# A change to a kernel

A Trainium2 kernel in Tile for eight cores. Each change is traced through the code before it is run; then its result is given, and at the end why.

## The inputs

From the reference program:

~~~python
D_MODEL = 1024
BATCH = 1
SEQ = 1024
DEPTH = 1
HGRN_WIDTH = D_MODEL
HGRN_HEADS = 8
HGRN_EXPAND = HGRN_WIDTH // HGRN_HEADS
HGRN_HEAD_V = HGRN_WIDTH // HGRN_HEADS
HGRN_FDIM = HGRN_HEADS * HGRN_EXPAND
GLA_HEADS = 4
GLA_KEY = D_MODEL // 2
GLA_VAL = D_MODEL
GLA_HEAD_K = GLA_KEY // GLA_HEADS
GLA_HEAD_V = GLA_VAL // GLA_HEADS
GLA_GATE_RANK = 16
GLA_GATE_TAU = 16.0
N_BRANCH = 2
CHUNK = 64
EPS = 1e-6
F_FLOOR = 1e-20
IN_SPLITS = (HGRN_FDIM, HGRN_FDIM, HGRN_WIDTH, HGRN_WIDTH,
             GLA_KEY, GLA_KEY, GLA_VAL, GLA_VAL,
             GLA_GATE_RANK,
             N_BRANCH * D_MODEL)
D_IN = sum(IN_SPLITS)
IN_OFFSETS = tuple(int(v) for v in np.cumsum(IN_SPLITS)[:-1])
kernel_name = "hybrid_hgrn2_gla_adaln"
_drawn_inputs = setup_float32
def setup_float32(seed: int = 0) -> dict:
    key = jax.random.key(0)
    ks = jax.random.split(key, 16)
    f32 = jnp.float32
    nrm = lambda k, shape, s: jax.random.normal(k, shape, f32) * s
    return {
        "x": nrm(ks[0], (BATCH, SEQ, D_MODEL), 1.0),
        "c": nrm(ks[1], (BATCH, D_MODEL), 1.0),
        "ada_w": nrm(ks[2], (DEPTH, D_MODEL, 3 * D_MODEL), 0.5 * D_MODEL ** -0.5),
        "ada_b": nrm(ks[3], (DEPTH, 3 * D_MODEL), 0.01),
        "norm_w": 1.0 + nrm(ks[4], (DEPTH, D_MODEL), 0.02),
        "w_in": nrm(ks[5], (DEPTH, D_MODEL, D_IN), D_MODEL ** -0.5),
        "hgrn_lb_logits": nrm(ks[6], (DEPTH, HGRN_FDIM), 0.5),
        "hgrn_norm_w": 1.0 + nrm(ks[7], (DEPTH, HGRN_WIDTH), 0.02),
        "gla_alpha_w": nrm(ks[8], (DEPTH, GLA_GATE_RANK, GLA_KEY), GLA_GATE_RANK ** -0.5),
        "gla_alpha_b": nrm(ks[9], (DEPTH, GLA_KEY), 0.1),
        "gla_norm_w": 1.0 + nrm(ks[10], (DEPTH, GLA_HEAD_V), 0.02),
        "w_branch": nrm(ks[11], (DEPTH, N_BRANCH, HGRN_WIDTH, D_MODEL), HGRN_WIDTH ** -0.5),
        "w_out": nrm(ks[12], (DEPTH, D_MODEL, D_MODEL), D_MODEL ** -0.5),
        "final_norm_w": 1.0 + nrm(ks[13], (D_MODEL,), 0.02),
    }
def setup_float32(seed=0):
    import zlib
    import numpy as np
    out = dict(_drawn_inputs(seed))
    spreads = {}
    factors = {'ada_b': 8.0,
     'norm_w': 8.0,
     'hgrn_norm_w': 8.0,
     'gla_alpha_b': 8.0,
     'gla_norm_w': 8.0,
     'final_norm_w': 2.741}
    for name, (base, spread) in spreads.items():
        noise = np.random.default_rng([zlib.crc32(name.encode()), seed]).standard_normal(out[name].shape)
        drawn = base * np.exp(spread * noise) if base else spread * noise
        out[name] = __import__('jax').numpy.asarray(drawn.astype(out[name].dtype))
    for name, factor in factors.items():
        out[name] = (out[name] * factor).astype(out[name].dtype)
    return out
def setup_inputs():
    return {k: jnp.asarray(v).astype(jnp.bfloat16) for k, v in setup_float32(0).items()}
~~~

## The kernel

This version passes the check below. Parts that the changes do not touch are left out, as marked.

~~~python
import numpy as np
import ml_dtypes
import concourse.bass as bass
from concourse import mybir
A = mybir.AluOpType
F = mybir.ActivationFunctionType
BF = mybir.dt.bfloat16
F32 = mybir.dt.float32
U16 = mybir.dt.uint16
I32 = mybir.dt.int32
EPS = 1e-6
F_FLOOR = 1e-20
# ... lines 13 to 32 left out
def kernel(tc, ins, outs):
# ... lines 34 to 37 left out
    ident_np = np.eye(128, dtype=np.float32).astype(ml_dtypes.bfloat16)
    s = np.arange(128)[:, None] % 32
    t = np.arange(32)[None, :]
    masks = []
    for n in MASKED:
        m = (s // (2 * n) == t // (2 * n)) & (s % (2 * n) < n) & (t % (2 * n) >= n)
        masks.append(np.broadcast_to(m[:, None, :], (128, 4, 32)))
    masks_np = np.ascontiguousarray(np.stack(masks, 1)).astype(np.uint16)
    dmask_np = np.ascontiguousarray(
        np.broadcast_to((s == t)[:, None, :], (128, 4, 32))
    ).astype(np.float32).astype(ml_dtypes.bfloat16)
    pair_np = (np.arange(128)[:, None] % 64 == np.arange(128)[None, :] % 64).astype(np.float32)
    ident_d = nc.inline_tensor(ident_np, name="c_ident")
    masks_d = nc.inline_tensor(masks_np, name="c_masks")
    dmask_d = nc.inline_tensor(dmask_np, name="c_dmask")
    pair_d = nc.inline_tensor(pair_np, name="c_pair")
    with (
        tc.manual_schedule(engines={mybir.EngineType.SP, mybir.EngineType.Activation, mybir.EngineType.Pool}),
        tc.sbuf_pool(name="c", bufs=1) as cp,
        tc.sbuf_pool(name="w", bufs=2) as wp,
        tc.sbuf_pool(name="ov", bufs=1) as ovp,
        tc.psum_pool(name="mm", bufs=4) as mmp,
        tc.psum_pool(name="at", bufs=4) as atp,
    ):
        pid = nc.sync.partition_id()
        head = nc.sync.snap(pid >> 1)
        def ov(shape, name, kb):
            return ovp.tile(shape, BF, name=name, offset=kb * 1024)
        def after(dma, ins_, cls=mybir.DependencyClass.Sync):
            tc.add_manual_dep(
                dma.ins, ins_.ins.name, mybir.DependencyInfo(cls, mybir.DependencyReason.DATA), reason="order"
            )
        cvec = cp.tile([128, 8], BF, name="cvec")
        nc.sync.dma_start(out=cvec[:], in_=ins["c"][0].rearrange("(p k) -> p k", k=8))
        adab = cp.tile([128, 3], BF, name="adab")
        nc.gpsimd.dma_start(out=adab[:], in_=ins["ada_b"][0].rearrange("(j p) -> p j", p=128))
        ident = cp.tile([128, 128], BF, name="ident")
        nc.gpsimd.dma_start(out=ident[:], in_=ident_d[:])
        normw = cp.tile([128, 8], BF, name="normw")
        nc.gpsimd.dma_start(out=normw[:], in_=ins["norm_w"][0].rearrange("(k p) -> p k", p=128))
        alpha_b = cp.tile([128, 1], BF, name="alpha_b")
        nc.gpsimd.dma_start(out=alpha_b[:], in_=ins["gla_alpha_b"][0].rearrange("(p o) -> p o", o=1))
        hnw = cp.tile([128, 1], BF, name="hnw")
        nc.gpsimd.dma_start(out=hnw[:], in_=ins["hgrn_norm_w"][0].rearrange("(p o) -> p o", o=1))
        gnw = cp.tile([128, 1], BF, name="gnw")
        nc.gpsimd.dma_start(out=gnw[:], in_=ins["gla_norm_w"][0].rearrange("(p o) -> p o", o=1))
        w_in_v = w_in.rearrange("(k p) d -> p k d", p=128)
        xv = x.rearrange("(j p) d -> j p d", p=128)
        xt = []
        def load_x(j):
            xj = ov([128, 1024], f"x{j}", 16 + 2 * j)
            xt.append(xj)
            return nc.sync.dma_start(out=xj[:], in_=xv[j])
        def load_w(name, col, kb):
            wt = ov([128, 8, 128], "w_" + name, kb)
            return wt, nc.sync.dma_start(out=wt[:], in_=w_in_v[:, :, bass.ds(col, 128)])
        for j in range(4):
            load_x(j)
        ada = ov([128, 8, 384], "ada", 32)
        nc.sync.dma_start(out=ada[:], in_=ins["ada_w"][0].rearrange("(p k) n -> p k n", k=8))
        for j in range(4, 8):
            load_x(j)
        ones = cp.tile([128, 128], BF, name="ones")
        nc.vector.memset(ones[:], 1.0)
        zeros = cp.tile([128, 128], BF, name="zeros")
        nc.vector.memset(zeros[:], 0.0)
        c128 = cp.tile([128, 1], BF, name="c128")
        nc.vector.memset(c128[:], 1.0 / 128)
        eps = cp.tile([128, 1], F32, name="eps")
        nc.vector.memset(eps[:], EPS)
        w_ga = cp.tile([128, 8, 32], BF, name="w_ga")
        nc.vector.memset(w_ga[:], 0.0)
        alpha_w = cp.tile([128, 128], BF, name="alpha_w")
        nc.vector.memset(alpha_w[:], 0.0)
        mod = cp.tile([128, 8, 3], F32, name="mod")
        rcvs = {
            (br, h): cp.tile([128, 8, 2, 64], BF, name=f"rcv{br}{h}") for br in range(2) for h in range(2)
        }
        exch = tc.collective(
            replica_groups=GROUPS, shared_outs=[mod[:]] + [t[:] for t in rcvs.values()], sems=5
# ... lines 118 to 127 stand in the diff
                nc.gpsimd.memset(asb[i][:], 0.0),
            ):
                pass
        csg = cp.tile([128, 8], F32, name="csg")
        nc.scalar.activation(csg[:], cvec[:], F.Sigmoid)
        csil = cp.tile([128, 8], BF, name="csil")
        nc.vector.tensor_tensor(out=csil[:], in0=csg[:], in1=cvec[:], op=A.mult)
        mps = mmp.tile([128, 512], F32, name="mps", tag="mm")
        for j in range(3):
            for k in range(8):
                nc.tensor.matmul(
                    mps[:, j : j + 1], lhsT=ada[:, k, 128 * j : 128 * j + 128], rhs=csil[:, k : k + 1],
                    start=(k == 0), stop=(k == 7),
                )
        mymod = cp.tile([128, 3], F32, name="mymod")
        mm_i = nc.vector.tensor_tensor(out=mymod[:], in0=mps[:, 0:3], in1=adab[:], op=A.add)
        inc = cc.remote_dma_broadcast_einops(mod[:], mymod[:], remote_sem=cc.sems[4], repeat="R p f -> S p R f")
        cc.wait_inc(cc.sems[4], inc, acquire=[mod[:]])
        w_hf, d0 = load_w("hf", 1024 + pid * 128, 0)
        after(d0, mm_i)
        w_hq, _ = load_w("hq", pid * 128, 2)
        nc.sync.dma_start(out=w_ga[:, :, 0:16], in_=w_in_v[:, :, 7168:7184])
        def late_dma(**kw):
            after(nc.gpsimd.dma_start(**kw), mm_i)
        for g in range(4):
            late_dma(out=alpha_w[32 * g : 32 * g + 16, :], in_=ins["gla_alpha_w"][0])
        masks_t = cp.tile([128, 5, 4, 32], U16, name="masks_t")
        late_dma(out=masks_t[:], in_=masks_d[:])
        dmask = cp.tile([128, 4, 32], BF, name="dmask")
        late_dma(out=dmask[:], in_=dmask_d[:])
        w_v = ov([128, 8, 256], "w_v", 4)
        nc.sync.dma_start(out=w_v[:, :, 0:128], in_=w_in_v[:, :, bass.ds(2048 + pid * 128, 128)])
        nc.sync.dma_start(out=w_v[:, :, 128:256], in_=w_in_v[:, :, bass.ds(5120 + pid * 128, 128)])
        w_gk, _ = load_w("gk", 4608 + head * 128, 8)
        w_gq, _ = load_w("gq", 4096 + head * 128, 10)
        w_hz, _ = load_w("hz", 3072 + pid * 128, 12)
        w_gz, _ = load_w("gz", 6144 + pid * 128, 14)
        pair = cp.tile([128, 128], F32, name="pair")
        late_dma(out=pair[:], in_=pair_d[:])
        fnw = cp.tile([128, 512], BF, name="fnw")
        fw = ins["final_norm_w"]
        for hh in range(2):
            late_dma(
# ... lines 171 to 202 stand in the diff
        modv = mod[:].rearrange("p a b -> p (a b)")
        def norm(h):
            for jj in range(4):
                j = 4 * h + jj
                if jj % 2 == 0:
                    sq = ov([128, 1024], f"sqa{j}", 38)
# ... lines 209 to 215 stand in the diff
            sl = slice(4 * h, 4 * h + 4)
            rsqrt(rx[:, sl], ssx[:, sl], 4, 1.0 / 1024)
            for jj in range(4):
                j = 4 * h + jj
                nc.vector.tensor_scalar(
                    out=xt[j][:], in0=xt[j][:], scalar1=rx[:, j : j + 1], scalar2=None, op0=A.mult
                )
        def transp(h):
            for k2 in range(4):
                tp = atp.tile([128, 2, 512], BF, name="tp", tag="at")
                for kk in range(2):
                    k = 2 * k2 + kk
                    for jj in range(4):
                        nc.tensor.transpose(
                            tp[:, kk, 128 * jj : 128 * jj + 128], xt[4 * h + jj][:, 128 * k : 128 * k + 128], ident[:]
                        )
                for kk in range(2):
                    k = 2 * k2 + kk
                    dst = hT[:, k, 512 * h : 512 * h + 512]
                    if kk == 0:
                        nc.vector.tensor_scalar(
                            out=dst, in0=tp[:, kk], scalar1=gsc[:, k : k + 1], scalar2=shf[:, k : k + 1],
                            op0=A.mult, op1=A.add,
                        )
                    else:
                        nc.scalar.activation(
                            dst, tp[:, kk], F.Identity, scale=gsc[:, k : k + 1], bias=shf[:, k : k + 1]
                        )
        with tc.manual_schedule(engines={mybir.EngineType.DVE}):
            norm(0)
            nc.vector.scalar_tensor_tensor(
                out=gsc[:], in0=modv[:, 8:16], scalar=1.0, in1=normw[:], op0=A.add, op1=A.mult
            )
            nc.vector.tensor_copy(out=shf[:], in_=modv[:, 0:8])
            transp(0)
            norm(1)
        def proj(wt, h):
            ps = mmp.tile([128, 512], F32, name="pj", tag="mm")
            for k in range(8):
                nc.tensor.matmul(
                    ps[:], lhsT=wt[:, k, :], rhs=hT[:, k, 512 * h : 512 * h + 512],
                    start=(k == 0), stop=(k == 7),
                )
            return ps
        def ct(ps):
            return ps[:].rearrange("p (c t) -> p c t", c=4)
        def tcv(ap):
# ... lines 263 to 270 stand in the diff
            nc.vector.tensor_scalar(
# ... lines 272 to 281 stand in the diff
            for h in range(2):
                gps = atp.tile([128, 512], F32, name="gaps", tag="at")
                for kk in range(2):
                    for g in range(4):
                        k = 2 * g + kk
                        nc.tensor.matmul(
                            gps[32 * g : 32 * g + 32, :], lhsT=w_ga[:, k, :], rhs=hT[:, k, 512 * h : 512 * h + 512],
                            start=(kk == 0), stop=(kk == 1), skip_group_check=True,
                        )
                ga = wp.tile([128, 512], BF, name="ga", tag="sg")
# ... lines 292 to 298 stand in the diff
                nc.scalar.activation(tot[:, 0:128, :], tot[:, 0:128, :], F.Exp, scale=-1.0 / 16.0)
# ... lines 300 to 309 stand in the diff
            for jj in range(2):
                ps = mmp.tile([128, 2, 256], F32, name="vps", tag="mm")
                for b in range(2):
                    tb = 4 * h + 2 * jj + b
                    for k in range(8):
                        nc.tensor.matmul(
                            ps[:, b, :], lhsT=hT[:, k, 128 * tb : 128 * tb + 128], rhs=w_v[:, k, :],
                            start=(k == 0), stop=(k == 7), skip_group_check=True,
                        )
                tb = 4 * h + 2 * jj
# ... lines 320 to 334 stand in the diff
                src = tot[:, o0 : o0 + nb, :].rearrange("p (b two) c -> p b two c", two=2)
                nc.vector.tensor_tensor(
# ... lines 337 to 347 stand in the diff
                qn = wp.tile([128, 128, 4], BF, name=f"q{2*n}", tag=f"q{2*n}")
                kn = wp.tile([128, 128, 4], BF, name=f"k{2*n}", tag=f"k{2*n}")
                hb = nb if pool_heavy else nb // 2
                for eng, src, dst, tt, b0, b1 in (
                    (nc.gpsimd, ks[n], kn, tk, 0, hb),
                    (nc.vector, ks[n], kn, tk, hb, nb),
                    (nc.vector, qs[n], qn, tq, 0, nb),
# ... lines 355 to 361 stand in the diff
                        in1=mul.unsqueeze(2).to_broadcast([128, b1 - b0, n, 4]),
                        op=A.mult,
                    )
                qs[2 * n], ks[2 * n] = qn, kn
            return dict(tot=tot, q0=q0, k1=k1, qs=qs, ks=ks)
        def att_b(br, h, st):
            q0, k1, qs, ks = st["q0"], st["k1"], st["qs"], st["ks"]
            sc0 = atp.tile([128, 4, 4, 32], F32, name="sc0", tag="at")
            sc1 = atp.tile([128, 3, 4, 32], F32, name="sc1", tag="at")
            plan = [(q0, k1, sc0, 0), (qs[1], ks[1], sc0, 1), (qs[2], ks[2], sc0, 2), (qs[4], ks[4], sc0, 3),
                    (qs[8], ks[8], sc1, 0), (qs[16], ks[16], sc1, 1)]
            for q, k, ps, idx in plan:
                for c in range(4):
                    for i in range(4):
                        nc.tensor.matmul(
                            ps[32 * i : 32 * i + 32, idx, c, :],
                            lhsT=k[:, 32 * i : 32 * i + 32, c], rhs=q[:, 32 * i : 32 * i + 32, c],
                            start=True, stop=True, skip_group_check=True,
                        )
            for c in range(4):
                for i in (0, 2):
                    nc.tensor.matmul(
                        sc1[32 * i : 32 * i + 32, 2, c, :],
                        lhsT=ks[32][:, 32 * i : 32 * i + 32, c], rhs=qs[32][:, 32 * i + 32 : 32 * i + 64, c],
                        start=True, stop=True, skip_group_check=True,
                    )
            sc2 = atp.tile([128, 4, 64], F32, name="sc2", tag="at")
            for c in range(4):
                nc.tensor.matmul(
                    sc2[0:64, c, :], lhsT=ks[64][:, 0:64, c], rhs=qs[64][:, 64:128, c],
                    start=True, stop=True, skip_group_check=True,
                )
            d = wp.tile([128, 4, 32], BF, name="dg", tag="dg")
# ... lines 395 to 401 stand in the diff
                )
            for i in (0, 2):
                nc.scalar.activation(
                    a[32 * i : 32 * i + 32, :, 32 * i + 32 : 32 * i + 64], sc1[32 * i : 32 * i + 32, 2], F.Copy
                )
            nc.scalar.activation(a[0:64, :, 64:128], sc2[0:64], F.Copy)
            ktp = atp.tile([128, 4, 128], BF, name="ktp", tag="at")
# ... lines 409 to 418 stand in the diff
            for c in range(nu):
                nc.tensor.matmul(
                    u[:, c, :], lhsT=kt[:, c, :], rhs=V[:, 4 * h + c, vs], start=True, stop=True, skip_group_check=True
                )
            sbf = []
            cur = S.get(br)
            if cur is not None:
                sb = wp.tile([128, 128], BF, name="sb", tag=f"sb{br}", bufs=4)
                nc.scalar.activation(sb[:], cur[:], F.Copy)
                sbf.append(sb)
            else:
                sbf.append(None)
            for c in range(nu):
                nxt = wp.tile([128, 128], F32, name="S", tag=f"S{br}", bufs=2)
                if cur is None:
                    nc.vector.tensor_copy(out=nxt[:], in_=u[:, c, :])
                else:
                    nc.vector.scalar_tensor_tensor(
                        out=nxt[:], in0=cur[:], scalar=tot[:, 254, c : c + 1], in1=u[:, c, :], op0=A.mult, op1=A.add
                    )
                cur = nxt
                if c < 3:
                    sb = wp.tile([128, 128], BF, name="sb", tag=f"sb{br}", bufs=4)
                    nc.scalar.activation(sb[:], cur[:], F.Copy)
                    sbf.append(sb)
            S[br] = cur
            o = atp.tile([128, 4, 128], F32, name="o", tag="at")
            for c in range(4):
                nc.tensor.matmul(
                    o[:, c, :], lhsT=V[:, 4 * h + c, vs], rhs=a[:, c, :], start=True, stop=(sbf[c] is None),
                    skip_group_check=True,
                )
                if sbf[c] is not None:
                    nc.tensor.matmul(
                        o[:, c, :], lhsT=sbf[c][:], rhs=qs[128][:, :, c], start=False, stop=True,
                        skip_group_check=True,
                    )
            ov_ = o[:].rearrange("p c t -> p (c t)")
            pay = wp.tile([128, 8, 2, 64], BF, name="pay", tag="pay")
            o2 = wp.tile([128, 512], BF, name="o2", tag="o2")
# ... lines 459 to 467 stand in the diff
            rs = cc.sems[2 * br + h]
            inc = cc.remote_dma_broadcast_einops(
                rcv[:].rearrange("p r f j -> p r (f j)"), pay[:].rearrange("p s f j -> p s (f j)"),
                remote_sem=rs, rearrange="R p S f -> S p R f",
            )
# ... lines 473 to 485 stand in the diff
        nalpha = cp.tile([128, 1], F32, name="nalpha")
        nc.gpsimd.tensor_scalar(out=nalpha[:], in0=alpha_b[:], scalar1=-1.0, scalar2=None, op0=A.mult)
        nwf = cp.tile([128, 2], F32, name="nwf")
        nc.gpsimd.tensor_copy(out=nwf[:, 0:1], in_=hnw[:])
        nc.gpsimd.tensor_copy(out=nwf[:, 1:2], in_=gnw[:])
# ... lines 491 to 497 stand in the diff
            xs = x[bass.ds(h * 512 + pid * 64, 64), :]
            for hh in range(2):
                nc.sync.dma_start(out=xo[64 * hh : 64 * hh + 64, :], in_=xs[:, 512 * hh : 512 * hh + 512])
            xown.append(xo)
        mgs = cp.tile([128, 2, 2, 512], BF, name="mgs")
        w_mg = []
        for q in range(4):
            wt = ov([128, 8, 512], f"w_mg{q}", 16 + 8 * q)
            for k2 in range(2):
                nc.sync.dma_start(
                    out=wt[:, 4 * k2 : 4 * k2 + 4],
                    in_=w_in_v[:, 4 * k2 : 4 * k2 + 4, 7184 + 512 * q : 7184 + 512 * q + 512],
                )
            w_mg.append(wt)
        totg = gla_dec()
        q0, k1 = gla_qk(0)
        vproj(0)
        att_b(0, 0, stH0)
        stG0 = att_a(1, 0, totg[0], q0, k1, True)
        szh0 = zgate(w_hz, 0, 0)
        szg0 = zgate(w_gz, 0, 1)
        rH0 = att_c(0, 0, stH0, szh0)
        q0, k1 = gla_qk(1)
        att_b(1, 0, stG0)
        stG1 = att_a(1, 1, totg[1], q0, k1, True)
        vproj(1)
        rG0 = att_c(1, 0, stG0, szg0)
        hin1 = hgrn_in(1)
        stH1 = att_a(0, 1, *hin1, False)
        att_b(1, 1, stG1)
        szg1 = zgate(w_gz, 1, 1)
        szh1 = zgate(w_hz, 1, 0)
        rG1 = att_c(1, 1, stG1, szg1)
        wo = ov([128, 8, 1024], "wo", 0)
        for k2 in range(4):
            nc.sync.dma_start(
# ... lines 534 to 541 stand in the diff
                nc.tensor.matmul(
                    gps[:, 128 * b : 128 * b + 128],
                    lhsT=gatc[:, 4 * hh + b : 4 * hh + b + 1].to_broadcast([128, 128]), rhs=ident[:],
# ... lines 545 to 552 stand in the diff
                for hh in range(2):
                    nc.tensor.matmul(
                        ps[64 * hh : 64 * hh + 64, :], lhsT=lhs(k), rhs=rhs(k, hh),
                        start=(k == 0), stop=(k == 7), skip_group_check=True,
                    )
            return ps
# ... lines 559 to 574 stand in the diff
            return m
        def rs_h(rcv):
            ps = mmp.tile([128, 512], F32, name="shp", tag="mm")
            for q in range(8):
                for hh in range(2):
                    nc.tensor.matmul(
                        ps[64 * hh : 64 * hh + 64, 0:1], lhsT=rcv[:, q, 1, :], rhs=c128[:],
                        start=(q == 0), stop=(q == 7), skip_group_check=True,
                    )
            rr = wp.tile([128, 1], F32, name="rrh", tag="rrh")
            rsqrt(rr[:], ps[:, 0:1], 1, 1.0 / 1024)
            return rr
        def tail_h(h, rcv, m1, rr):
            tps = mmp.tile([128, 4, 128], F32, name="tps", tag="mm")
            nc.tensor.matmul(
                tps[:].rearrange("p b t -> p (b t)"), lhsT=zeros[:], rhs=m1[:], start=True, stop=False,
                skip_group_check=True,
            )
            for b in range(4):
                nc.tensor.matmul(
                    tps[:, b, :], lhsT=m1[:, 128 * b : 128 * b + 128], rhs=ident[:],
                    start=False, stop=False, skip_group_check=True,
                )
            ops = mmp.tile([128, 512], F32, name="ops", tag="mm")
            nc.tensor.matmul(ops[:], lhsT=ident[:], rhs=xown[h][:], start=True, stop=False, skip_group_check=True)
            ps = branch(0, lambda k: rcv[:, k, 0, :])
            m0 = wp.tile([128, 512], BF, name="mg0", tag="mg0", bufs=1)
            mt = wp.tile([128, 4, 128], BF, name="mt", tag="mt", bufs=1)
            for half in range(2):
                sl = slice(256 * half, 256 * half + 256)
                nc.vector.scalar_tensor_tensor(
                    out=m0[:, sl], in0=ps[:, sl], scalar=rr[:], in1=mgs[:, 0, h, sl], op0=A.mult, op1=A.mult
                )
            for b in range(4):
                nc.tensor.matmul(
                    tps[:, b, :], lhsT=m0[:, 128 * b : 128 * b + 128], rhs=ident[:],
                    start=False, stop=True, skip_group_check=True,
                )
            nc.vector.tensor_copy(out=mt[:, 0:2], in_=tps[:, 0:2])
            nc.scalar.activation(mt[:, 2:4], tps[:, 2:4], F.Copy)
            for b in range(4):
                for kh in range(2):
                    for hh in range(2):
                        nc.tensor.matmul(
                            ops[64 * hh : 64 * hh + 64, :], lhsT=mt[:, b, 64 * kh : 64 * kh + 64],
                            rhs=wo[:, 4 * kh + b, 512 * hh : 512 * hh + 512],
                            start=False, stop=(b == 3 and kh == 1), skip_group_check=True,
                        )
            sq = wp.tile([128, 512], BF, name="sqf", tag="o2")
            sf = wp.tile([128, 1], F32, name="sf", tag="sf")
            nc.scalar.activation(sq[:], ops[:], F.Square, accum_out=sf[:])
            sps = mmp.tile([128, 512], F32, name="sps", tag="mm")
            nc.tensor.matmul(sps[:, 0:1], lhsT=pair[:], rhs=sf[:], start=True, stop=True)
            rf = wp.tile([128, 1], F32, name="rf", tag="rf")
            rsqrt(rf[:], sps[:, 0:1], 1, 1.0 / 1024)
            y = wp.tile([128, 512], BF, name="yf", tag="sg")
            nc.vector.scalar_tensor_tensor(
                out=y[:], in0=ops[:], scalar=rf[:], in1=fnw[:], op0=A.mult, op1=A.mult
            )
            inc = fc.remote_dma_broadcast_einops(fin[:, h], y[:], remote_sem=fc.sems[h], repeat="R p f -> S p R f")
            fc.wait_inc(fc.sems[h], inc, acquire=[fin[:, h]])
# ... lines 636 to 642 stand in the diff
        mg(0, 0)
# ... lines 644 to 656 stand in the diff
~~~

## The check

Each version is built for the chip and then run in the instruction-level simulator with its race detector on. The run must end, and the outputs must be finite and agree with the reference within bounds. A version can fail by a data race, a semaphore race, a deadlock, NaN or inf, wrong values, a read of memory that it has not written, or a refusal by the build. The simulator fills memory that was never written with NaN and refuses most reads of bytes that still belong to an earlier tile. Tile gives a tile its slot at its first write; tiles of one tag take their slots in the order in which the code first writes them, while other ready work may be reordered; a deadlock over slots is found when the kernel is built.

## Change 1, to the kernel above

~~~diff
--- before.py
+++ after.py
@@ -118,10 +118,10 @@
         )
         cc = exch.__enter__()
         NPAIR = 127
-        tq = [cp.tile([128, NPAIR, 2, 4], BF, name=f"tq{i}") for i in range(2)]
-        tk = [cp.tile([128, NPAIR, 2, 4], BF, name=f"tk{i}") for i in range(2)]
-        asb = [cp.tile([128, 4, 128], BF, name=f"asb{i}") for i in range(2)]
-        for i in range(2):
+        tq = [cp.tile([128, NPAIR, 2, 4], BF, name=f"tq{i}") for i in range(3)]
+        tk = [cp.tile([128, NPAIR, 2, 4], BF, name=f"tk{i}") for i in range(3)]
+        asb = [cp.tile([128, 4, 128], BF, name=f"asb{i}") for i in range(3)]
+        for i in range(3):
             for j in (
                 nc.gpsimd.memset(tq[i][:, :, 0, :], 1.0),
                 nc.gpsimd.memset(tk[i][:, :, 1, :], 1.0),
@@ -171,32 +171,33 @@
                 out=fnw[64 * hh : 64 * hh + 64, :],
                 in_=fw[512 * hh : 512 * hh + 512].unsqueeze(0).to_broadcast([64, 512]),
             )
-        wb = cp.tile([128, 2, 8, 1024], BF, name="wb")
+        wb = [None, cp.tile([128, 8, 1024], BF, name="wb1")]
         def load_wb(br):
             for k2 in range(4):
                 nc.sync.dma_start(
-                    out=wb[:, br, 2 * k2 : 2 * k2 + 2],
+                    out=wb[br][:, 2 * k2 : 2 * k2 + 2],
                     in_=ins["w_branch"][0, br].rearrange("(k p) d -> p k d", p=128)[:, 2 * k2 : 2 * k2 + 2],
                 )
         load_wb(1)
-        def rsqrt(dst, src, n, inv):
+        def rsqrt(dst, src, n, inv, eng=None):
+            eng = eng or nc.vector
             v = wp.tile([128, n], F32, name="nwv", tag=f"nwv{n}", bufs=1)
-            nc.vector.tensor_scalar(out=v[:], in0=src, scalar1=inv, scalar2=EPS, op0=A.mult, op1=A.add)
+            eng.tensor_scalar(out=v[:], in0=src, scalar1=inv, scalar2=EPS, op0=A.mult, op1=A.add)
             yi = wp.tile([128, n], I32, name="nwy", tag=f"nwy{n}", bufs=1)
-            nc.vector.tensor_scalar(
+            eng.tensor_scalar(
                 out=yi[:], in0=v[:].bitcast(I32), scalar1=-0.5, scalar2=float(0x5F3759DF), op0=A.mult, op1=A.add
             )
             y = yi[:].bitcast(F32)
             a = wp.tile([128, n], F32, name="nwa", tag=f"nwa{n}", bufs=1)
             for it in range(2):
-                nc.vector.tensor_tensor(out=a[:], in0=y, in1=y, op=A.mult)
-                nc.vector.scalar_tensor_tensor(out=a[:], in0=a[:], scalar=-0.5, in1=v[:], op0=A.mult, op1=A.mult)
-                nc.vector.scalar_tensor_tensor(
+                eng.tensor_tensor(out=a[:], in0=y, in1=y, op=A.mult)
+                eng.scalar_tensor_tensor(out=a[:], in0=a[:], scalar=-0.5, in1=v[:], op0=A.mult, op1=A.mult)
+                eng.scalar_tensor_tensor(
                     out=(dst if it == 1 else y), in0=a[:], scalar=1.5, in1=y, op0=A.add, op1=A.mult
                 )
         ssx = cp.tile([128, 8], F32, name="ssx")
         rx = cp.tile([128, 8], F32, name="rx")
-        hT = cp.tile([128, 8, 1024], BF, name="hT")
+        hT = ov([128, 8, 1024], "hT", 48)
         gsc = cp.tile([128, 8], F32, name="gsc")
         shf = cp.tile([128, 8], F32, name="shf")
         gatc = cp.tile([128, 8], BF, name="gatc")
@@ -209,7 +210,7 @@
                     nc.scalar.activation(sq[:], xt[j][:], F.Square, accum_out=ssx[:, j : j + 1])
                 else:
                     sq = ov([128, 1024], f"sqd{j}", 40)
-                    nc.vector.scalar_tensor_tensor(
+                    (nc.vector if h == 0 else nc.gpsimd).scalar_tensor_tensor(
                         out=sq[:], in0=xt[j][:], scalar=1.0, in1=xt[j][:], op0=A.mult, op1=A.mult,
                         accum_out=ssx[:, j : j + 1],
                     )
@@ -263,8 +264,8 @@
             return ap.rearrange("p t c -> p c t")
         V = cp.tile([128, 8, 256], BF, name="V")
         def hgrn_in(h):
-            tot = wp.tile([128, 256, 4], F32, name="toth", tag="tot", bufs=3)
-            k1 = wp.tile([128, 128, 4], BF, name="k1h", tag="k1", bufs=3)
+            tot = wp.tile([128, 256, 4], F32, name="toth", tag="tot", bufs=4)
+            k1 = wp.tile([128, 128, 4], BF, name="k1h", tag="k1", bufs=4)
             ps = proj(w_hf, h)
             nc.scalar.activation(tcv(tot[:, 0:128, :]), ct(ps), F.Sigmoid)
             nc.scalar.activation(tcv(k1[:]), ct(ps), F.Sigmoid, scale=-1.0)
@@ -272,10 +273,8 @@
                 out=tot[:, 0:128, :], in0=tot[:, 0:128, :], scalar1=F_FLOOR, scalar2=None, op0=A.max
             )
             ps = proj(w_hq, h)
-            sg = wp.tile([128, 512], BF, name="sg", tag="sg")
-            nc.scalar.activation(sg[:], ps[:], F.Sigmoid)
-            q0 = wp.tile([128, 128, 4], BF, name="q0h", tag="q0", bufs=3)
-            nc.vector.tensor_tensor(out=tcv(q0[:]), in0=ct(ps), in1=sg[:].rearrange("p (c t) -> p c t", c=4), op=A.mult)
+            q0 = wp.tile([128, 128, 4], BF, name="q0h", tag="q0", bufs=4)
+            nc.scalar.activation(tcv(q0[:]), ct(ps), F.Silu)
             return tot, q0, k1
         def gla_dec():
             tots = []
@@ -292,7 +291,7 @@
                 nc.vector.tensor_copy(out=ga[:], in_=gps[:])
                 ps = mmp.tile([128, 512], F32, name="alp", tag="mm")
                 nc.tensor.matmul(ps[:], lhsT=alpha_w[:], rhs=ga[:], start=True, stop=True)
-                tot = wp.tile([128, 256, 4], F32, name="totg", tag="tot", bufs=3)
+                tot = wp.tile([128, 256, 4], F32, name="totg", tag="tot", bufs=4)
                 nc.scalar.activation(tcv(tot[:, 0:128, :]), ct(ps), F.Softplus, scale=-1.0, bias=nalpha[:])
                 tots.append(tot)
             for tot in tots:
@@ -300,10 +299,10 @@
             return tots
         def gla_qk(h):
             ps = proj(w_gk, h)
-            k1 = wp.tile([128, 128, 4], BF, name="k1g", tag="k1", bufs=3)
+            k1 = wp.tile([128, 128, 4], BF, name="k1g", tag="k1", bufs=4)
             nc.scalar.activation(tcv(k1[:]), ct(ps), F.Copy)
             ps = proj(w_gq, h)
-            q0 = wp.tile([128, 128, 4], BF, name="q0g", tag="q0", bufs=3)
+            q0 = wp.tile([128, 128, 4], BF, name="q0g", tag="q0", bufs=4)
             nc.scalar.activation(tcv(q0[:]), ct(ps), F.Copy, scale=128.0 ** -0.5)
             return q0, k1
         def vproj(h):
@@ -320,15 +319,16 @@
                 nc.scalar.activation(V[:, tb : tb + 2, :], ps[:], F.Copy)
         def zgate(wt, h, br):
             ps = proj(wt, h)
-            sg = wp.tile([128, 512], BF, name="sgz", tag="sg")
-            nc.scalar.activation(sg[:], ps[:], F.Sigmoid)
             sz = wp.tile([128, 512], BF, name=f"sz{br}", tag=f"sz{br}")
-            nc.vector.scalar_tensor_tensor(
-                out=sz[:], in0=ps[:], scalar=nwf[:, br : br + 1], in1=sg[:], op0=A.mult, op1=A.mult
-            )
+            nc.scalar.activation(sz[:], ps[:], F.Silu)
             return sz
         S = {}
+        def slot(br, h):
+            return br + br * h
         def att_a(br, h, tot, q0, k1, pool_heavy):
+            sl_ = slot(br, h)
+            abf = wp.tile([128, 128, 4], BF, name="abf", tag="abf")
+            nc.scalar.activation(abf[:], tot[:, 0:128, :], F.Copy)
             for n in LEVELS:
                 o0, nb = _level_off(n), 128 // n
                 o1 = _level_off(2 * n) if n < 64 else 254
@@ -337,11 +337,11 @@
                     out=tot[:, o1 : o1 + nb // 2, :], in0=src[:, :, 0, :], in1=src[:, :, 1, :], op=A.mult
                 )
             tv = tot[:, 0:254, :].rearrange("p (b two) c -> p b two c", two=2)
-            nc.scalar.activation(tk[br][:, :, 0, :], tv[:, :, 1, :], F.Copy)
-            nc.scalar.activation(tq[br][:, :, 1, :], tv[:, :, 0, :], F.Copy)
+            nc.scalar.activation(tk[sl_][:, :, 0, :], tv[:, :, 1, :], F.Copy)
+            nc.scalar.activation(tq[sl_][:, :, 1, :], tv[:, :, 0, :], F.Copy)
             qs, ks = {}, {1: k1}
             q1 = wp.tile([128, 128, 4], BF, name="q1", tag="q1")
-            nc.vector.tensor_tensor(out=q1[:], in0=q0[:], in1=tot[:, 0:128, :], op=A.mult)
+            nc.vector.tensor_tensor(out=q1[:], in0=q0[:], in1=abf[:], op=A.mult)
             qs[1] = q1
             for n in LEVELS:
                 nb, po = 128 // n, _level_off(n) // 2
@@ -355,7 +355,7 @@
                 ):
                     if b0 == b1:
                         continue
-                    mul = tt[br][:, po : po + nb // 2].rearrange("p b two c -> p (b two) c")[:, b0:b1]
+                    mul = tt[sl_][:, po : po + nb // 2].rearrange("p b two c -> p (b two) c")[:, b0:b1]
                     eng.tensor_tensor(
                         out=dst[:, b0 * n : b1 * n].rearrange("p (b n) c -> p b n c", n=n),
                         in0=src[:, b0 * n : b1 * n].rearrange("p (b n) c -> p b n c", n=n),
@@ -395,7 +395,7 @@
             nc.vector.tensor_tensor(out=d[:], in0=sc0[:, 0], in1=dmask[:], op=A.mult)
             for li, (ps, idx) in enumerate(((sc0, 1), (sc0, 2), (sc0, 3), (sc1, 0), (sc1, 1))):
                 nc.vector.copy_predicated(out=d[:], mask=masks_t[:, li], data=ps[:, idx])
-            a = asb[br]
+            a = asb[slot(br, h)]
             for i in range(4):
                 nc.vector.tensor_copy(
                     out=a[32 * i : 32 * i + 32, :, 32 * i : 32 * i + 32], in_=d[32 * i : 32 * i + 32]
@@ -409,10 +409,10 @@
             for c in range(4):
                 nc.tensor.transpose(ktp[:, c, :], ks[128][:, :, c], ident[:])
             kt = wp.tile([128, 4, 128], BF, name="kt", tag="kt")
-            nc.vector.tensor_copy(out=kt[:], in_=ktp[:])
+            nc.scalar.activation(kt[:], ktp[:], F.Copy)
             st["kt"] = kt
         def att_c(br, h, st, sz):
-            tot, qs, kt, a = st["tot"], st["qs"], st["kt"], asb[br]
+            tot, qs, kt, a = st["tot"], st["qs"], st["kt"], asb[slot(br, h)]
             u = atp.tile([128, 4, 128], F32, name="u", tag="at")
             vs = slice(128 * br, 128 * br + 128)
             nu = 4 if h == 0 else 3
@@ -459,9 +459,9 @@
             nc.scalar.activation(o2[:], ov_, F.Square)
             ssp = atp.tile([128, 512], F32, name="ssp", tag="at")
             nc.tensor.matmul(ssp[:], lhsT=ones[:], rhs=o2[:], start=True, stop=True)
-            nc.vector.tensor_tensor(
-                out=pay[:, :, 0, :], in0=ov_.rearrange("p (s j) -> p s j", s=8),
-                in1=sz[:].rearrange("p (s j) -> p s j", s=8), op=A.mult,
+            nc.vector.scalar_tensor_tensor(
+                out=pay[:, :, 0, :], in0=ov_.rearrange("p (s j) -> p s j", s=8), scalar=nwf[:, br : br + 1],
+                in1=sz[:].rearrange("p (s j) -> p s j", s=8), op0=A.mult, op1=A.mult,
             )
             nc.scalar.activation(pay[:, :, 1, :], ssp[:].rearrange("p (s j) -> p s j", s=8), F.Copy)
             rcv = rcvs[br, h]
@@ -473,13 +473,17 @@
             cc.wait_inc(rs, inc, acquire=[rcv[:]])
             return rcv
         def rs_g(h, rcv):
-            t = wp.tile([128, 4, 64], F32, name="ssg", tag=f"ssg{h}", bufs=1)
+            t = wp.tile([128, 4, 64], F32, name="ssg", tag="ssg", bufs=1)
             r2 = rcv[:].rearrange("p (g two) f j -> p g two f j", two=2)
-            nc.vector.tensor_tensor(out=t[:], in0=r2[:, :, 0, 1, :], in1=r2[:, :, 1, 1, :], op=A.add)
-            nc.scalar.activation(t[:], t[:], F.Ln, scale=1.0 / 256, bias=eps[:])
-            r = wp.tile([128, 4, 64], BF, name="rrg", tag=f"rrg{h}", bufs=1)
-            nc.scalar.activation(r[:], t[:], F.Exp, scale=-0.5)
-            return r
+            nc.gpsimd.tensor_tensor(out=t[:], in0=r2[:, :, 0, 1, :], in1=r2[:, :, 1, 1, :], op=A.add)
+            r = wp.tile([128, 4, 64], F32, name="rrg", tag="rrg", bufs=1)
+            rsqrt(r[:].rearrange("p g j -> p (g j)"), t[:].rearrange("p g j -> p (g j)"), 256, 1.0 / 256, nc.gpsimd)
+            yg = wp.tile([128, 8, 64], BF, name="yg", tag="yg")
+            nc.gpsimd.tensor_tensor(
+                out=yg[:].rearrange("p (g two) j -> p g two j", two=2), in0=r2[:, :, :, 0, :],
+                in1=r[:].unsqueeze(2).to_broadcast([128, 4, 2, 64]), op=A.mult,
+            )
+            return yg
         hin0 = hgrn_in(0)
         transp(1)
         stH0 = att_a(0, 0, *hin0, False)
@@ -491,7 +495,6 @@
         hown = cp.tile([128, 8, 2, 64], BF, name="hown")
         for h in range(2):
             nc.sync.dma_start(out=hown[:, :, h, :], in_=hT[:, :, bass.ds(h * 512 + pid * 64, 64)])
-        load_wb(0)
         xown = []
         for h in range(2):
             xo = cp.tile([128, 512], BF, name=f"xown{h}")
@@ -534,8 +537,10 @@
                 out=wo[:, 2 * k2 : 2 * k2 + 2],
                 in_=ins["w_out"][0].rearrange("(k p) d -> p k d", p=128)[:, 2 * k2 : 2 * k2 + 2],
             )
+        wb[0] = ov([128, 8, 1024], "wb0", 48)
+        load_wb(0)
         nc.vector.tensor_copy(out=gatc[:], in_=modv[:, 16:24])
-        gate = wp.tile([128, 1024], BF, name="gate", tag="tot", bufs=3)
+        gate = wp.tile([128, 1024], BF, name="gate", tag="tot", bufs=4)
         for hh in range(2):
             gps = mmp.tile([128, 512], F32, name="gps", tag="mm")
             for b in range(4):
@@ -545,8 +550,9 @@
                     start=True, stop=True, skip_group_check=True,
                 )
             nc.scalar.activation(gate[:, 512 * hh : 512 * hh + 512], gps[:], F.Copy)
-        for k in range(8):
-            nc.vector.tensor_tensor(out=wo[:, k], in0=wo[:, k], in1=gate[:], op=A.mult)
+        def scale_wo(eng, ks):
+            for k in ks:
+                eng.tensor_tensor(out=wo[:, k], in0=wo[:, k], in1=gate[:], op=A.mult)
         def pair_gemm(lhs, rhs, name):
             ps = mmp.tile([128, 512], F32, name=name, tag="mm")
             for k in range(8):
@@ -559,16 +565,10 @@
         def mg(br, h):
             ps = pair_gemm(lambda k: hown[:, k, h, :], lambda k, hh: w_mg[2 * br + hh][:, k, :], "mgp")
             nc.scalar.activation(mgs[:, br, h, :], ps[:], F.Sigmoid)
-        fin = hT[:].rearrange("p (h q) (r d) -> p h (q r) d", h=2, r=2)
+        fin = ov([128, 2, 8, 512], "fin", 16)[:]
         def branch(br, y):
-            return pair_gemm(y, lambda k, hh: wb[:, br, k, 512 * hh : 512 * hh + 512], "ups")
-        def tail_g(h, rcv, rr):
-            r2 = rcv[:].rearrange("p (g two) f j -> p g two f j", two=2)
-            yg = wp.tile([128, 8, 64], BF, name="yg", tag="yg", bufs=1)
-            nc.vector.tensor_tensor(
-                out=yg[:].rearrange("p (g two) j -> p g two j", two=2), in0=r2[:, :, :, 0, :],
-                in1=rr[:].unsqueeze(2).to_broadcast([128, 4, 2, 64]), op=A.mult,
-            )
+            return pair_gemm(y, lambda k, hh: wb[br][:, k, 512 * hh : 512 * hh + 512], "ups")
+        def tail_g(h, yg):
             ps = branch(1, lambda k: yg[:, k, :])
             m = wp.tile([128, 512], BF, name="mg1", tag="mg1")
             nc.vector.tensor_tensor(out=m[:], in0=ps[:], in1=mgs[:, 1, h, :], op=A.mult)
@@ -636,7 +636,8 @@
             ov_ = out[0, 512 * h : 512 * h + 512, :].rearrange("(r j) d -> j r d", r=8)
             for hh, eng in ((0, nc.sync), (1, nc.scalar)):
                 eng.dma_start(out=ov_[:, :, 512 * hh : 512 * hh + 512], in_=fin[64 * hh : 64 * hh + 64, h])
-        rsg0 = rs_g(0, rG0)
+        yg0 = rs_g(0, rG0)
+        scale_wo(nc.gpsimd, range(4))
         mg(1, 0)
         mg(1, 1)
         att_b(0, 1, stH1)
@@ -644,13 +645,14 @@
         mg(0, 1)
         rH1 = att_c(0, 1, stH1, szh1)
         exch.__exit__(None, None, None)
+        yg1 = rs_g(1, rG1)
+        scale_wo(nc.vector, range(4, 8))
         fin_x = tc.collective(replica_groups=GROUPS, shared_outs=[fin], sems=2, stream="fin")
         fc = fin_x.__enter__()
         rrh0 = rs_h(rH0)
-        m0 = tail_g(0, rG0, rsg0)
-        rsg1 = rs_g(1, rG1)
+        m0 = tail_g(0, yg0)
         tail_h(0, rH0, m0, rrh0)
-        m1 = tail_g(1, rG1, rsg1)
+        m1 = tail_g(1, yg1)
         rrh1 = rs_h(rH1)
         tail_h(1, rH1, m1, rrh1)
         fin_x.__exit__(None, None, None)
~~~

### Trace

1. Hunks in order.
- `tq`, `tk`, `asb`: two copies become three, and all three are memset on Pool.
- `wb` splits into `wb1` in pool `c` and a late `wb0` at ov 48 KiB. `rsqrt` gains an engine argument. `hT` moves to ov 48 KiB.
- `norm`: odd j of h=1 squares on Pool.
- `hgrn_in`, `gla_dec`, `gla_qk`: `tot`, `k1`, `q0` get 4 buffers; `q0` in `hgrn_in` uses Silu.
- `zgate`: Silu only; `nwf` moves to the payload product in `att_c`.
- `att_a`: new tile `abf`, and slots `br + br * h`. `att_b`: `kt` is copied by ScalarE.
- `rs_g`: all on Pool, now returning `yg`. `tail_g` takes `yg`.
- `load_wb(0)` goes after the `wo` load. `scale_wo` is split between Pool and DVE.
- `fin`: an ov tile at 16 KiB.
- End: `rs_g(1)` and the second half of `scale_wo` come before the `fin` collective.

2. Space, per partition. `tq` and `tk` each hold 127·2·4·2 = 2032 B, padded to 2048, so one more of each is +4096. `asb` +1024. `tot` +4096. `k1` and `q0` +1024 each. `abf`, two buffers of 1024, +2048. The n=256 `nwv`, `nwy`, `nwa` add 3072. `ssg` goes from two 1024 tiles to one, −1024. `rrg` goes from two of 512 to one of 1024, 0. `yg` goes to two buffers, +1024. That is +16384. `wb` loses 16384 in pool `c`. `hT` loses 16384 in `c`, and ov grows from 48 to 64 KiB, +16384. The sum is 0, so the new layout takes what the passing one took.

3. Ov layout over time. x tiles hold 16–32, `ada` 32–38, `sqa` 38–40, `sqd` 40–42, weights 0–16. `hT` takes 8·1024·2 = 16 KiB at 48–64, where nothing earlier lives. `w_mg` q=0..3 takes 16–24, 24–32, 32–40, 40–48. `wb0` is 16 KiB at 48–64, after `hT`. `fin` is 2·8·512·2 = 16 KiB at 16–32, over `w_mg0` and `w_mg1`. Each overlap is between tiles with disjoint lives if first writes follow last reads.

4. Is `hT` still read when `wb0` is loaded? Its readers are `proj`, `gla_dec`, `vproj` and the two `hown` DMAs. The last projections are `zgate(w_gz, 1, 1)` and `zgate(w_hz, 1, 0)`, both written above `wb[0] = ov(...)`. `mg` reads `hown`, not `hT`. The load can wait for the release without needing a later SP instruction: the SP instructions behind it are output stores. No reader of `wb[0]` comes earlier; `branch(0, ...)` is in `tail_h`. Closed.

5. Could a peer's broadcast land in `fin` while this core still reads `w_mg0`? `mg(0, 0)` and `mg(0, 1)` read `w_mg[0]` and `w_mg[1]`, and are written before `fin_x = tc.collective(... shared_outs=[fin] ...)`. The Python tile is made before the `mg` calls, but its slot comes at its first write, which is the collective's acquisition of `shared_outs`. That acquisition must wait for the two `w_mg` tiles' release. The old `fin` viewed `hT`, also memory with earlier readers, so the same entry had to order those. The offset is fixed, hence equal on all cores. The view keeps shape [128, 2, 8, 512], so `fin[:, h]` is unchanged. The collective's internals are not printed; this is a residual risk.

6. Slots of `tq`, `tk`, `asb`. `slot` gives (0,0)=0, (0,1)=0, (1,0)=1, (1,1)=2; maximum 2, three exist. Does `att_c` read the `asb` that `att_b` wrote? Both use `slot(br, h)`. All three are memset by `range(3)`, so the constant halves of `tq`/`tk` and the zero blocks of `asb` are written. Branch 0 reuses slot 0 for h=1, where tile dependencies order the ScalarE writes behind earlier reads.

7. `abf`: `nc.scalar.activation(abf[:], tot[:, 0:128, :], F.Copy)` reads the base level, after the clamp for HGRN or after `F.Exp` for GLA. The level products write from column 128 up, leaving 0:128 alone. `q1` was already rounded to bf16, so the extra rounding is one bf16 step. The third `abf` (`att_a(1,1)`) waits for the first `q1` multiply, already possible since `att_a(0,0)`. No cycle.

8. Ring of `tot`: toth0, totg0, totg1, toth1, then `gate` as the fifth, in toth0's slot. The last reader of toth0 is `tot[:, 254, ...]` in `att_c(0,0)`, long before. `k1` and `q0` have four users and four buffers, so no wait. `kt`: the third copy needs the first released by `u` in `att_c(0,0)`, which precedes `att_b(1,1)`. The fourth needs `att_c(1,0)`, which precedes `att_b(0,1)`. ScalarE's fixed order therefore closes. `ktp` is bf16 PSUM, and ScalarE may read any dtype there.

9. Values. Silu(x) = x·sigmoid(x), the same as the old pair of instructions in `hgrn_in`. The old gate was z·`nwf`·sigmoid(z); now Silu(z) is multiplied by `nwf[:, br]` and `ov_` in `att_c`. The sum of squares is taken from `ov_` alone in both versions. `nwf` is filled on Pool before the first `att_c`. The DVE operands are one PSUM tensor, one SBUF tensor and an SBUF scalar, within the PSUM single-input rule.

10. `rs_g` on Pool. All operands are SBUF: `rcv`, `t`, `r`, `yg`. The Trainium skill bars GpSimd from PSUM, and none is used. Mean is sum/256 plus EPS as before, and the inverse root is now two Newton steps, the routine already used elsewhere. The integer step goes through fp32 as on DVE: it is a `tensor_scalar`, not the exact integer add that the skill names for an all-int32 `TENSOR_TENSOR`. `t` flattens to 256 columns, matching n=256. `yg` has two buffers for two users; the single `ssg`, `rrg` and `nw*256` slots are reused in Pool order.

11. Does Pool's fixed order deadlock? `rs_g(0)` waits for G0 payloads, which every core sends before its own `rs_g(0)`. Then `scale_wo` on k=0..3 waits for `wo` and `gate`, whose producers need no later Pool work. Then comes H1's send. `rs_g(1)` waits for G1, sent before. `fin` work follows. No backward edge, within a core or across cores.

12. `scale_wo`: Pool takes 0..3 and DVE 4..7, disjoint columns covering all 8, both before `tail_h` reads `wo`. Both operands are bf16 SBUF.

13. Pool consecutive hazards: the skill warns that Pool cores do not wait for one another between instructions when one reads partitions that another core wrote. Every Pool chain here stays on its own partition, and Tile adds the semaphores.

14. `norm(1)` on Pool: `scalar_tensor_tensor` with `accum_out=ssx[:, j : j + 1]`, on SBUF x tiles. j=5 and 7 write different columns from ScalarE's 4 and 6. `sqd5` waits for `sqd3`'s release by DVE. DVE's `rsqrt` waits for the column. Pool's earlier work includes memsets and late DMAs behind `mm_i`, none of it needing norm(1). Is an accumulator output legal on GpSimd? The Trainium skill does not say; no printed line refuses it. This is the principal build risk, along with the three-operand form in `rsqrt`.

15. Weighing. Every buffer move closes and the space sum is unchanged. The riskiest new access is the remote write into `fin` over `w_mg0/1`, closed by `shared_outs=[fin]` standing after `mg(0, 1)`. The remaining doubt is the builder's acceptance of the Pool accumulator form. The forecast is a pass.

Verdict before the run: it passes the check (chance of passing: 71 in 100).

### Result

The version was refused by the build.

~~~text
ValueError: I-330: Engine Pool is invalid for TensorScalarPtr instruction. Must be DVE. A scalar_tensor_tensor runs only on the Vector engine (DVE), and the compiler refuses the program. Use nc.vector.scalar_tensor_tensor
~~~

## Why change 1 failed

Another version passed the same check. Against the failing version:

~~~diff
--- before.py
+++ after.py
@@ -190,11 +190,15 @@
             y = yi[:].bitcast(F32)
             a = wp.tile([128, n], F32, name="nwa", tag=f"nwa{n}", bufs=1)
             for it in range(2):
+                o_ = dst if it == 1 else y
                 eng.tensor_tensor(out=a[:], in0=y, in1=y, op=A.mult)
-                eng.scalar_tensor_tensor(out=a[:], in0=a[:], scalar=-0.5, in1=v[:], op0=A.mult, op1=A.mult)
-                eng.scalar_tensor_tensor(
-                    out=(dst if it == 1 else y), in0=a[:], scalar=1.5, in1=y, op0=A.add, op1=A.mult
-                )
+                if eng is nc.gpsimd:
+                    eng.tensor_tensor(out=a[:], in0=a[:], in1=v[:], op=A.mult)
+                    eng.tensor_scalar(out=a[:], in0=a[:], scalar1=-0.5, scalar2=1.5, op0=A.mult, op1=A.add)
+                    eng.tensor_tensor(out=o_, in0=a[:], in1=y, op=A.mult)
+                else:
+                    eng.scalar_tensor_tensor(out=a[:], in0=a[:], scalar=-0.5, in1=v[:], op0=A.mult, op1=A.mult)
+                    eng.scalar_tensor_tensor(out=o_, in0=a[:], scalar=1.5, in1=y, op0=A.add, op1=A.mult)
         ssx = cp.tile([128, 8], F32, name="ssx")
         rx = cp.tile([128, 8], F32, name="rx")
         hT = ov([128, 8, 1024], "hT", 48)
@@ -202,18 +206,17 @@
         shf = cp.tile([128, 8], F32, name="shf")
         gatc = cp.tile([128, 8], BF, name="gatc")
         modv = mod[:].rearrange("p a b -> p (a b)")
+        def sumsq(j, on_act):
+            if on_act:
+                sq = ov([128, 1024], f"sqa{j}", 38)
+                nc.scalar.activation(sq[:], xt[j][:], F.Square, accum_out=ssx[:, j : j + 1])
+            else:
+                sq = ov([128, 1024], f"sqd{j}", 40)
+                nc.vector.scalar_tensor_tensor(
+                    out=sq[:], in0=xt[j][:], scalar=1.0, in1=xt[j][:], op0=A.mult, op1=A.mult,
+                    accum_out=ssx[:, j : j + 1],
+                )
         def norm(h):
-            for jj in range(4):
-                j = 4 * h + jj
-                if jj % 2 == 0:
-                    sq = ov([128, 1024], f"sqa{j}", 38)
-                    nc.scalar.activation(sq[:], xt[j][:], F.Square, accum_out=ssx[:, j : j + 1])
-                else:
-                    sq = ov([128, 1024], f"sqd{j}", 40)
-                    (nc.vector if h == 0 else nc.gpsimd).scalar_tensor_tensor(
-                        out=sq[:], in0=xt[j][:], scalar=1.0, in1=xt[j][:], op0=A.mult, op1=A.mult,
-                        accum_out=ssx[:, j : j + 1],
-                    )
             sl = slice(4 * h, 4 * h + 4)
             rsqrt(rx[:, sl], ssx[:, sl], 4, 1.0 / 1024)
             for jj in range(4):
@@ -243,12 +246,17 @@
                             dst, tp[:, kk], F.Identity, scale=gsc[:, k : k + 1], bias=shf[:, k : k + 1]
                         )
         with tc.manual_schedule(engines={mybir.EngineType.DVE}):
+            for j in range(4):
+                sumsq(j, j % 2 == 0)
             norm(0)
+            for j in range(4, 7):
+                sumsq(j, True)
             nc.vector.scalar_tensor_tensor(
                 out=gsc[:], in0=modv[:, 8:16], scalar=1.0, in1=normw[:], op0=A.add, op1=A.mult
             )
             nc.vector.tensor_copy(out=shf[:], in_=modv[:, 0:8])
             transp(0)
+            sumsq(7, False)
             norm(1)
         def proj(wt, h):
             ps = mmp.tile([128, 512], F32, name="pj", tag="mm")
~~~

The build refuses a `scalar_tensor_tensor` placed on the Pool engine. The rule comes from the message: "Engine Pool is invalid for TensorScalarPtr instruction. Must be DVE."

Change 1 makes such instructions in two places. In `norm`, `(nc.vector if h == 0 else nc.gpsimd).scalar_tensor_tensor(` runs on Pool for j=5 and j=7, with `accum_out`. In `rsqrt`, the engine argument turns both forms into `eng.scalar_tensor_tensor`, and `rs_g` passes `nc.gpsimd`. That gives two instructions per Newton round, four per call and eight over the two `rs_g` calls. With the two in `norm`, ten are illegal.

The message does not say which one it met. The pair in `norm(1)` is issued before the `rs_g` calls, so it is the likely one; clearing it alone would leave the eight in `rsqrt`.

The repair removes both, and it is a cure. Under `if eng is nc.gpsimd:` the two forms in the round become `tensor_tensor`, `tensor_scalar`, `tensor_tensor`, computing y·(1.5 − 0.5·v·y²) as before. `sumsq` offers only `nc.scalar.activation` or `nc.vector.scalar_tensor_tensor`: j=4, 5, 6 go to ScalarE and j=7 to DVE.

In the kernel before the change, the same lines named `nc.vector` outright.

On a chip. The build refuses this version, so no program exists and nothing reaches a chip.

The trace in hindsight. Step 14 reached the line in `norm` and asked the wrong question: "Is an accumulator output legal on GpSimd?" The message objects to the instruction itself, with or without an accumulator. The step then treated "no printed line refuses it" as leave to go on, and step 15 turned the doubt into a pass.

Step 10 had the other eight before it. It checked that the operands are in SBUF and that the integer step is fp32, but never listed the opcodes that `eng` issues on Pool. Step 14 does set "the three-operand form in `rsqrt`" beside the principal build risk, but settles nothing about it, and step 15 drops it: the only doubt left there is "the Pool accumulator form".

The printed code gave a hint. Every `scalar_tensor_tensor` in the passing kernel is on `nc.vector`, while its Pool instructions are `memset`, `tensor_copy`, `tensor_scalar`, `tensor_tensor` and DMAs. That shows no prohibition, but it marks the form as untried on Pool.

Step 2's zero balance agrees with a recount from the printed shapes. Step 15 names no second fault.

To carry over. When a change moves work to Pool, or passes an engine into a helper, list every instruction type the helper then issues and check each for that engine: by the message, `scalar_tensor_tensor` runs only on the Vector engine.
